# A change to a kernel

A Trainium2 kernel in raw Bass for eight cores. Each change is traced through the code before it is run; then its result is given, and at the end why.

## The inputs

From the reference program:

~~~python
D_MODEL = 1024
BATCH = 1
SEQ = 1024
DEPTH = 1
MIX_WIDTH = D_MODEL
ATTN_WIDTH = MIX_WIDTH // 2
POOL_WIDTH = MIX_WIDTH - ATTN_WIDTH
N_DIFF_HEADS = 4
DIFF_HEAD_DIM = ATTN_WIDTH // N_DIFF_HEADS // 2
DIFF_V_DIM = 2 * DIFF_HEAD_DIM
POOL_WINDOWS = (2, 4, 8, 16)
N_POOL_GROUPS = len(POOL_WINDOWS)
POOL_GROUP_DIM = POOL_WIDTH // N_POOL_GROUPS
IN_WIDTH = 3 * ATTN_WIDTH + POOL_WIDTH
FF_MULTIPLE = 256
D_FF = ((8 * D_MODEL + 3 * FF_MULTIPLE - 1) // (3 * FF_MULTIPLE)) * FF_MULTIPLE
Q_BLOCK = 128
NORM_EPS = 1e-5
kernel_name = "hymba_diffattn_multiscale_pool_block"
_drawn_inputs = setup_inputs
def setup_inputs(seed: int = 0) -> dict:
    key = jax.random.key(seed)
    ks = jax.random.split(key, 14)
    f32 = jnp.float32
    def nrm(k, shape, fan_in):
        return jax.random.normal(k, shape, f32) * (fan_in ** -0.5)
    def gain(k, shape):
        return 1.0 + 0.02 * jax.random.normal(k, shape, f32)
    return {
        "x": jax.random.normal(ks[0], (BATCH, SEQ, D_MODEL), f32),
        "norm1_g": gain(ks[1], (DEPTH, D_MODEL)),
        "w_in": nrm(ks[2], (DEPTH, D_MODEL, IN_WIDTH), D_MODEL),
        "lam_qk": 0.1 * jax.random.normal(ks[3], (DEPTH, 4, DIFF_HEAD_DIM), f32),
        "subln_g": gain(ks[4], (DEPTH, DIFF_V_DIM)),
        "pool_w": nrm(ks[5], (DEPTH, N_POOL_GROUPS, POOL_GROUP_DIM, POOL_GROUP_DIM), POOL_GROUP_DIM),
        "pool_scale": gain(ks[6], (DEPTH, POOL_WIDTH)),
        "w_out": nrm(ks[7], (DEPTH, MIX_WIDTH, D_MODEL), MIX_WIDTH),
        "norm2_g": gain(ks[8], (DEPTH, D_MODEL)),
        "w_gate": nrm(ks[9], (DEPTH, D_MODEL, D_FF), D_MODEL),
        "w_up": nrm(ks[10], (DEPTH, D_MODEL, D_FF), D_MODEL),
        "w_down": nrm(ks[11], (DEPTH, D_FF, D_MODEL), D_FF),
        "final_g": gain(ks[12], (D_MODEL,)),
    }
def setup_inputs(seed=0):
    import zlib
    import numpy as np
    out = dict(_drawn_inputs(seed))
    spreads = {}
    factors = {'lam_qk': 8.0, 'subln_g': 5.884, 'pool_scale': 5.288, 'norm2_g': 5.004, 'final_g': 2.894}
    for name, (base, spread) in spreads.items():
        noise = np.random.default_rng([zlib.crc32(name.encode()), seed]).standard_normal(out[name].shape)
        drawn = base * np.exp(spread * noise) if base else spread * noise
        out[name] = __import__('jax').numpy.asarray(drawn.astype(out[name].dtype))
    for name, factor in factors.items():
        out[name] = (out[name] * factor).astype(out[name].dtype)
    return out
~~~

## The kernel

This version passes the check below. Parts that the changes do not touch are left out, as marked.

~~~python
import math
from contextlib import ExitStack
import numpy as np
import concourse.bass as bass
from concourse import mybir
F32 = mybir.dt.float32
F32R = mybir.dt.float32r
ALU = mybir.AluOpType
ACT = mybir.ActivationFunctionType
CORES = 8
P = 128
BANK = 512
KIB = 1024
SEQ = D = 1024
HD = 64
H = G = 4
FF = 2816
NT = SEQ // P
KD = D // P
HALF = SEQ // 2
ATTN = H * P
POOL_WINDOWS = (2, 4, 8, 16)
NORM_EPS = 1e-5
LAMBDA_INIT = 0.8 - 0.6 * math.exp(-0.3 * 0)
SCALE = HD ** -0.5
MASKED = -1.0e30
HIGHEST = 3.0e38
DMA_SCRATCH = 1024
RUNS = 4
RUN = P // RUNS
STRETCH = SEQ // RUNS
HALO = max(POOL_WINDOWS)
SEEN = HALO + RUN
OWN = RUNS * SEEN
OTILE = OWN // 2
SPLIT = 6
FC = 256
NCH = FF // FC
FB = FC // P
GU_SLOTS, DN_SLOTS, DN_HIGH = 5, 4, 3
def hybrid_block(nc, x_all, x_first, x_cols, x_own, x_res, w_q, w_k012, w_k3, w_v, w_u, w_out, w_gu, w_dn, g1_col, g2, gf, lam,
                 subln_col, pool_w, pscale_col, q_pos, inv_count, out):
    with ExitStack() as ctx:
        def sem(name):
            return ctx.enter_context(nc.semaphore(name))
        def at(name, offset, shape, dt=F32):
            return nc.alloc_sbuf_tensor_at(name, [P, *shape], dt, offset=offset)
        RA = 2 * KIB
        RB = RA + 64 * KIB
        RC = RB + 64 * KIB
        RD = RC + 32 * KIB
        RE = RD + 28 * KIB
        RF = RE + 16 * KIB
# ... lines 54 to 89 left out
        x2 = at("x2", RD + 24 * KIB, [D])
# ... lines 91 to 96 left out
        h2n = at("h2n", RE, [D])
        h2T_hi = at("h2T_hi", RE + 4 * KIB, [KD, P], F32R)
        h2T_lo = at("h2T_lo", RE + 8 * KIB, [KD, P], F32R)
        y_out = at("y_out", RE + 12 * KIB, [D])
        mask = at("mask", RF, [SEQ])
        g2_row = at("g2_row", RF, [D])
        gf_row = at("gf_row", RF, [D])
        rs_row = at("rs_row", RF + 4 * KIB, [SEQ])
        counts = at("counts", RF + 4 * KIB, [P])
# ... lines 106 to 110 left out
        ident = at("ident", RF + 14 * KIB, [P])
        small = [RF + 14 * KIB + 512]
        def tiny(name, n):
            offset, small[0] = small[0], small[0] + 32 * -(-n // 8)
            return at(name, offset, [n])
        g1c, pscale, sub_gain = tiny("g1c", KD), tiny("pscale", G), tiny("sub_gain", 2)
        qpos, mhalf = tiny("qpos", 2), tiny("mhalf", NT)
        lam_sum, lam_exp, neg_lam = tiny("lam_sum", 2), tiny("lam_exp", 2), tiny("neg_lam", 2)
        ones, rs_o = tiny("ones", 2), tiny("rs_o", OWN)
# ... lines 120 to 124 left out
        ss_2, ms_2, rs_2 = tiny("ss_2", 2), tiny("ms_2", 2), tiny("rs_2", 2)
        ss_3, ms_3, rs_3 = tiny("ss_3", 3), tiny("ms_3", 3), tiny("rs_3", 2)
        gu_at = [RC, RB, RB + 16 * KIB, RA, RA + 16 * KIB]
        dn_at = [RB + 56 * KIB, RB + 48 * KIB, RA + 32 * KIB, RA + 40 * KIB]
        gu_hi_at = [RB + 32 * KIB, RD]
        dn_hi_at = [RD + 16 * KIB, RA + 48 * KIB, RA + 56 * KIB]
        gu_raw = [at(f"gu_raw{i}", o, [KD, 2 * FC]) for i, o in enumerate(gu_at)]
# ... lines 132 to 136 left out
        PS = ctx.enter_context(nc.psum_tensor("PS", [P, 8, BANK], F32))
        def bank(b):
            return PS[:, b, :]
        K_BANK = {(0, 0): 0, (0, 1): 1, (1, 0): 2, (1, 1): 3, (2, 0): 4, (2, 1): 5, (3, 0): 4, (3, 1): 5}
        SX_BANK, SO_BANK, RS_BANK, S_BANK, T_BANK = 7, 6, 7, 0, 6
        Q_BANK = (7, 6, 7, 6)
        U_BANK = (4, 5, 0, 2)
        Y_BANK, AT_BANK, A_BANK, H2_BANK, GU_BANK, FT_BANK = 7, 6, 2, 6, 2, 4
        WARM_BANK = 7
        def sum_col(t, n=1):
            return bank(SX_BANK)[:, t:t + n] if t < 4 else bank(SO_BANK)[:, 2 + t:2 + t + n]
        def k_done(h, half):
            return 2 * h + half + 1
        WK_PARTS = (slice(0, 1), slice(1, 2), slice(2, 4), slice(4, 6), slice(6, 8))
        WK_PART_OF = (0, 1, 2, 2, 3, 3, 4, 4)
        WK3 = len(WK_PARTS)
        WO_PARTS = (slice(4, 6), slice(0, 2), slice(2, 4), slice(6, 8))
        WO_AFTER = {0: (0,), 2: (1, 2), 4: (3,), 6: ()}
        OUT_PARTS = (slice(0, 640), slice(640, D))
        LAST_PARTS = (slice(0, HALF), slice(HALF, HALF + 256), slice(HALF + 256, D))
        LAST_BANKS = (0, 6, 7)
        def last_product(i):
            return bank(LAST_BANKS[i])[:, 0:LAST_PARTS[i].stop - LAST_PARTS[i].start]
        def runs(ap):
            return ap.rearrange("p (r n) -> p r n", r=RUNS)
        def u_cols(g):
            return slice(HALO - POOL_WINDOWS[g], SEEN)
# ... lines 164 to 171 left out
        x2_here, g2_here, gf_here = sem("x2_here"), sem("g2_here"), sem("gf_here")
# ... lines 173 to 186 left out
        s_mm, s_read, exp_done, att_ready = sem("s_mm"), sem("s_read"), sem("exp_done"), sem("att_ready")
# ... lines 188 to 190 left out
        sq_a, sq_a_v, ms_a_ready, pow_a, an_ready, at_mm, at_hi, at_lo = (
            sem("sq_a"), sem("sq_a_v"), sem("ms_a_ready"), sem("pow_a"), sem("an_ready"), sem("at_mm"), sem("at_hi"), sem("at_lo"))
        wo_hi, wo_lo, o_mm = sem("wo_hi"), sem("wo_lo"), sem("o_mm")
        x2_ready, sq_2, pow_2, h2_ready = sem("x2_ready"), sem("sq_2"), sem("pow_2"), sem("h2_ready")
        h2_mm, h2_hi, h2_lo = sem("h2_mm"), sem("h2_hi"), sem("h2_lo")
        gu_hi, gu_lo, dn_hi, dn_lo = sem("gu_hi"), sem("gu_lo"), sem("dn_hi"), sem("dn_lo")
        gu_mm, silu_done, gated_ready, ft_mm, act_hi_ready, act_lo_ready = (
            sem("gu_mm"), sem("silu_done"), sem("gated_ready"), sem("ft_mm"), sem("act_hi_ready"), sem("act_lo_ready"))
        d_mm, right_sum, y_sum, y_gain, sq_3, pow_3, out_done = (
            sem("d_mm"), sem("right_sum"), sem("y_sum"), sem("y_gain"), sem("sq_3"), sem("pow_3"), sem("out_done"))
        y_ready = [sem(f"y_ready{i}") for i in range(2)]
        def halves(i):
            return slice(i * HALF, (i + 1) * HALF)
        def block_cols(i):
            return slice(i * P, (i + 1) * P)
        def xt_part(n):
            return (0, halves(n)) if n < 2 else (n - 1, slice(0, SEQ))
        block = ctx.enter_context(nc.Block())
        @block.sync
        def _(sp):
            def load_xt(n):
                k, cols = xt_part(n)
                sp.dma_start(xT_raw[:, k, cols], x_first[n] if k == 0 else x_cols[k - 1]).then_inc(xt_here[n], 16)
            def load_wk(i):
                ks = WK_PARTS[i]
                sp.dma_start(wk_raw[:, ks, :], w_k012[ks].rearrange("k p n -> p k n")).then_inc(wk_here[i], 16)
            def load_x(t):
                sp.dma_start(xn[:, :, t, :], x_all[t * P:(t + 1) * P, :].rearrange("p (i n) -> p i n", i=2)).then_inc(x_here[t], 16)
            def load_wq(h):
                sp.dma_start(wq[:, h, :, :], w_q[h]).then_inc(wq_here[h], 16)
# ... lines 221 to 226 left out
            for i in range(2, 5):
                load_wk(i)
                load_xt(2 * i - 1)
                load_xt(2 * i)
            sp.dma_start(xo[:, :, :], x_own).then_inc(xo_here, 16)
            load_wq(0)
            sp.dma_start(qpos[:, 0:1], q_pos).then_inc(qpos_here, 16)
            load_wq(1)
            sp.dma_start(lam_in[:, :, :], lam).then_inc(consts_here, 16)
            sp.dma_start(sub_gain[:, 1:2], subln_col).then_inc(consts_here, 16)
            sp.dma_start(wk3_raw[:, :, :], w_k3).then_inc(wk_here[WK3], 16)
            for t in range(4):
                load_x(t)
# ... lines 240 to 242 left out
                load_x(t)
            sp.dma_start(inv_cnt[:, :, :], inv_count).then_inc(inv_here, 16)
            sp.dma_start(pscale[:, :], pscale_col).then_inc(pool_here, 16)
            sp.dma_start(pw[:, :, :], pool_w).then_inc(pool_here, 16)
            for g in range(G):
                sp.wait_ge(q_mm, g + 1)
                sp.dma_start(wu[g][:, :, :], w_u[g]).then_inc(wu_here[g], 16)
            sp.wait_ge(k_mm, 2 * H)
            for t in range(SPLIT, NT):
                load_x(t)
            def load_wo(i):
                sp.dma_start(wo_raw[:, WO_PARTS[i], :], w_out[WO_PARTS[i].start // 2]).then_inc(wo_here[i], 16)
            def load_wv(i):
                ks = slice(2 * i, 2 * i + 2)
                sp.wait_ge(u_mm, i + 1)
                sp.dma_start(wv[:, ks, :], w_v[i]).then_inc(wv_here[i], 16)
            load_wo(0)
            for i in range(4):
# ... lines 261 to 263 left out
            load_wo(3)
            def load_gu(c):
                if c >= GU_SLOTS:
                    sp.wait_ge(gu_mm, c - GU_SLOTS + 1)
                for i in range(2):
                    ks = slice(4 * i, 4 * i + 4)
                    sp.dma_start(gu_raw[c % GU_SLOTS][:, ks, :], w_gu[c, i]).then_inc(gu_here[c % GU_SLOTS][i], 16)
            def load_dn(c):
                if c >= DN_SLOTS:
                    sp.wait_ge(d_mm, c - DN_SLOTS + 1)
                sp.dma_start(dn_raw[c % DN_SLOTS][:, :, :], w_dn[c]).then_inc(dn_here[c % DN_SLOTS], 16)
            sp.wait_ge(s_read, 2 * H)
            sp.dma_start(g2_row[:, :], g2).then_inc(g2_here, 16)
            sp.wait_ge(t_mm, 2 * H)
            load_gu(0)
            sp.wait_ge(y_mm, 1)
            load_dn(0)
            sp.wait_ge(z_mm, KD // 2)
            load_gu(1)
            sp.wait_ge(z_mm, KD)
            sp.dma_start(x2[:, :], x_res).then_inc(x2_here, 16)
            load_gu(2)
            load_dn(1)
            sp.wait_ge(o_mm, 2)
            for c in range(2, NCH):
                if c + 1 < NCH:
                    load_gu(c + 1)
                load_dn(c)
                if c == 2:
                    sp.wait_ge(h2_ready, 2)
                    sp.dma_start(gf_row[:, :], gf).then_inc(gf_here, 16)
            sp.wait_ge(y_ready[0], 1)
            sp.dma_start(out[:, OUT_PARTS[0]], y_out[:, OUT_PARTS[0]]).then_inc(out_done, 16)
            sp.wait_ge(out_done, 32)
        @block.gpsimd
        def _(gp):
            chain = [0]
            def link(ins):
                chain[0] += 1
                ins.then_inc(poolc, 1)
                gp.wait_ge(poolc, chain[0])
            nc.gpsimd.iota(counts[:, :], pattern=[[37, P]], base=1, channel_multiplier=61,
                           allow_small_or_imprecise_dtypes=True).then_inc(counts_set, 1)
            link(nc.gpsimd.memset(ident[:, :], 0.0))
            nc.gpsimd.affine_select(out=ident[:, :], in_=ident[:, :], compare_op=ALU.not_equal, fill=1.0,
                                    base=0, pattern=[[-1, P]], channel_multiplier=1).then_inc(ident_set, 1)
            nc.gpsimd.memset(ones[:, :], 1.0).then_inc(ones_set, 1)
            nc.gpsimd.iota(kpos[:, :], pattern=[[1, SEQ]], base=0, channel_multiplier=0,
                           allow_small_or_imprecise_dtypes=True).then_inc(kpos_set, 1)
            nc.gpsimd.memset(mhalf[:, :], -0.5).then_inc(mhalf_set, 1)
            gp.wait_ge(mhalf_set, 1)
            def root_x(i):
                ts = slice(4 * i, 4 * i + 4)
                gp.wait_ge(ms_x_ready, i + 1)
                nc.gpsimd.tensor_tensor(rs_x[:, ts], ms_x[:, ts], mhalf[:, 0:4], ALU.pow).then_inc(pow_x, 1)
            root_x(0)
            root_x(1)
            gp.wait_ge(ms_o_ready, 1)
            nc.gpsimd.tensor_tensor(rs_c[0:OTILE, :], ms_o[0:OTILE, :], mhalf[0:OTILE, 0:2], ALU.pow).then_inc(pow_o, 1)
            gp.wait_ge(ms_a_ready, 1)
            nc.gpsimd.tensor_tensor(sc_a[:, :], ms_a[:, :], mhalf[:, 0:H], ALU.pow).then_inc(pow_a, 1)
            def root_parts(parts, ready, ss, ms, rs, done):
                gp.wait_ge(ready, 1)
                link(nc.gpsimd.tensor_scalar(ms[:, 0:1], ss[:, 0:1], NORM_EPS, None, ALU.add))
                for i in range(1, parts):
                    gp.wait_ge(ready, i + 1)
                    link(nc.gpsimd.tensor_tensor(ms[:, i:i + 1], ms[:, i - 1:i], ss[:, i:i + 1], ALU.add))
                nc.gpsimd.tensor_tensor(rs[:, 0:1], ms[:, parts - 1:parts], mhalf[:, 0:1], ALU.pow).then_inc(done, 1)
            root_parts(2, sq_2, ss_2, ms_2, rs_2, pow_2)
            root_parts(len(LAST_PARTS), sq_3, ss_3, ms_3, rs_3, pow_3)
        @block.scalar
        def _(act):
            nc.scalar.preload_act_table_set("natural_log_exp_and_others")
            def high_wk(i):
                ks = WK_PARTS[i]
                act.wait_ge(wk_here[i], 16)
                nc.scalar.copy(wk_high[:, ks, :], wk_raw[:, ks, :]).then_inc(wk_hi, 1)
            def high_wk3():
                act.wait_ge(wk_here[WK3], 16)
                nc.scalar.copy(wk3_high[:, :, :], wk3_raw[:, :, :]).then_inc(wk_hi, 1)
            def high_xt(n):
                k, cols = xt_part(n)
                act.wait_ge(xt_here[n], 16)
                nc.scalar.activation(xT_hi[:, k, cols], xT_raw[:, k, cols], ACT.Copy, scale=g1c[:, k:k + 1]).then_inc(xt_hi, 1)
            def square_xt(k):
                nc.scalar.activation(sq[k][:, :], xT_raw[:, k, :], ACT.Square).then_inc(sq_x, 1)
            def high_h(t):
                act.wait_ge(x_here[t], 16)
                act.wait_ge(pow_x, t // 4 + 1)
                nc.scalar.activation(xn_hi[:, :, t, :], xn[:, :, t, :], ACT.Copy, scale=rs_x[:, t:t + 1]).then_inc(hn_hi, 1)
            def late_h(t):
                act.wait_ge(x_here[t], 16)
                act.wait_ge(pow_x, t // 4 + 1)
                nc.scalar.activation(xn[:, :, t, :], xn[:, :, t, :], ACT.Copy, scale=rs_x[:, t:t + 1]).then_inc(hn_late, 1)
            def copy_rs(i):
                act.wait_ge(rs_mm, i + 1)
                nc.scalar.copy(rs_row[:, halves(i)], bank(RS_BANK)).then_inc(rs_row_ready, 1)
            def copy_rs_own():
                act.wait_ge(ro_mm, 1)
                nc.scalar.copy(rs_o[:, :], bank(SO_BANK)[:, 0:OWN]).then_inc(rs_o_ready, 1)
            def exps(h):
                for r in range(2):
                    i = 2 * h + r
                    act.wait_ge(s_read, i + 1)
                    nc.scalar.activation(prob[:, h % 2, r, :], prob[:, h % 2, r, :], ACT.Exp, bias=nbias[:, i:i + 1],
                                         scale=-1.0, accum_out=lsum[:, i:i + 1]).then_inc(exp_done, 1)
# ... lines 370 to 379 left out
            def high_y():
                act.wait_ge(y_mm, 1)
                act.wait_ge(pool_here, 32)
                for g in range(G):
                    nc.scalar.activation(mix_hi[:, H + g, :], bank(Y_BANK)[:, block_cols(g)], ACT.Copy,
                                         scale=pscale[:, g:g + 1]).then_inc(y_hi, 1)
# ... lines 386 to 434 left out
            def high_wo(i):
                act.wait_ge(wo_here[i], 16)
                if i == 3:
                    act.wait_ge(y_mm, 1)
                nc.scalar.copy(wo_high[:, WO_PARTS[i], :], wo_raw[:, WO_PARTS[i], :]).then_inc(wo_hi, 1)
            def high_gu(c, i):
                ks = slice(4 * i, 4 * i + 4)
                act.wait_ge(gu_here[c % GU_SLOTS][i], 16 * (c // GU_SLOTS + 1))
                if c < 2:
                    act.wait_ge(z_mm, KD // 2 if (c, i) == (0, 0) else KD)
                else:
                    act.wait_ge(gu_mm, c - 1)
                nc.scalar.copy(gu_high[c % 2][:, ks, :], gu_raw[c % GU_SLOTS][:, ks, :]).then_inc(gu_hi, 1)
# ... lines 448 to 457 left out
            def high_dn(c):
                act.wait_ge(dn_here[c % DN_SLOTS], 16 * (c // DN_SLOTS + 1))
                if c == 0:
                    act.wait_ge(z_mm, KD)
                elif c < DN_HIGH:
                    act.wait_ge(o_mm, 2)
                else:
                    act.wait_ge(d_mm, c - DN_HIGH + 1)
                nc.scalar.copy(dn_high[c % DN_HIGH][:, :, :], dn_raw[c % DN_SLOTS][:, :, :]).then_inc(dn_hi, 1)
            high_gu(0, 1)
            act.wait_ge(a_mm, 1)
            for h in range(2):
                nc.scalar.activation(a_n[:, h, :], bank(A_BANK + h)[:, 0:P], ACT.Square,
                                     accum_out=ss_a[:, h:h + 1]).then_inc(sq_a, 1)
            high_gu(1, 0)
            act.wait_ge(at_mm, 1)
            nc.scalar.activation(mix_hi[:, 0:H, :], bank(AT_BANK).rearrange("p (h c) -> p h c", c=P), ACT.Copy,
                                 scale=sub_gain[:, 0:1]).then_inc(at_hi, 1)
            high_gu(1, 1)
            def high_h2(i):
                act.wait_ge(h2_mm, i + 1)
                nc.scalar.copy(h2T_hi[:, 4 * i:4 * i + 4, :],
                               bank(H2_BANK + i).rearrange("p (n c) -> p n c", c=P)).then_inc(h2_hi, 1)
            def square_x2(i):
                act.wait_ge(x2_ready, i + 1)
                nc.scalar.activation(y_out[:, halves(i)], x2[:, halves(i)], ACT.Square, scale=D ** -0.5,
                                     accum_out=ss_2[:, i:i + 1]).then_inc(sq_2, 1)
            high_h2(0)
            square_x2(0)
            square_x2(1)
            high_h2(1)
            high_dn(0)
            act.wait_ge(pow_2, 1)
            def silu(c):
                act.wait_ge(gu_mm, c + 1)
                if c >= 2:
                    act.wait_ge(gated_ready, c - 1)
                nc.scalar.activation(silu_g[:, c % 2, :], bank(GU_BANK + c % 2)[:, 0:FC], ACT.Silu,
                                     scale=rs_2[:, 0:1]).then_inc(silu_done, 1)
            def high_act(c):
                act.wait_ge(ft_mm, c + 1)
                if c >= 2:
                    act.wait_ge(d_mm, c - 1)
                nc.scalar.copy(act_hi[:, c % 2, :], bank(FT_BANK + c % 2)[:, 0:FC]).then_inc(act_hi_ready, 1)
            for c in range(NCH):
                silu(c)
# ... lines 504 to 508 left out
                if c + 1 < NCH:
                    high_dn(c + 1)
            high_act(NCH - 1)
            for i, cols in enumerate(LAST_PARTS):
                act.wait_ge(y_sum, i + 1)
                nc.scalar.activation(h2n[:, cols], x2[:, cols], ACT.Square, scale=D ** -0.5,
                                     accum_out=ss_3[:, i:i + 1]).then_inc(sq_3, 1)
            act.wait_ge(pow_3, 1)
            act.wait_ge(y_gain, len(LAST_PARTS))
            nc.scalar.activation(y_out[:, OUT_PARTS[1]], y_out[:, OUT_PARTS[1]], ACT.Copy, scale=rs_3[:, 0:1]).then_inc(y_ready[1], 1)
            act.wait_ge(y_ready[1], 1)
            nc.scalar.dma_start(out[:, OUT_PARTS[1]], y_out[:, OUT_PARTS[1]]).then_inc(out_done, 16)
        @block.vector
        def _(ve):
            chain = [0]
            def link(ins):
                chain[0] += 1
                ins.then_inc(dvec, 1)
                ve.wait_ge(dvec, chain[0])
            def low_wk(i):
                ks = WK_PARTS[i]
                ve.wait_ge(wk_hi, i + 1)
                nc.vector.tensor_tensor(wk_low[:, ks, :], wk_raw[:, ks, :], wk_high[:, ks, :].bitcast(F32),
                                        ALU.subtract).then_inc(wk_lo, 1)
            def low_wk3():
                ve.wait_ge(wk_hi, WK3 + 1)
                nc.vector.tensor_tensor(wk3_low[:, :, :], wk3_raw[:, :, :], wk3_high[:, :, :].bitcast(F32),
                                        ALU.subtract).then_inc(wk_lo, 1)
# ... lines 537 to 544 left out
            def low_h(t):
                ve.wait_ge(hn_hi, t + 1)
                nc.vector.scalar_tensor_tensor(out=xn_lo[:, :, t, :], in0=xn[:, :, t, :], scalar=rs_x[:, t:t + 1],
                                               in1=xn_hi[:, :, t, :].bitcast(F32), op0=ALU.mult,
                                               op1=ALU.subtract).then_inc(hn_lo, 1)
            def add_squares(k):
                ve.wait_ge(sq_x, k + 1)
                if k > 1:
                    ve.wait_ge(sum_x, k - 1)
                nc.vector.tensor_tensor(sq[0][:, :], sq[0][:, :], sq[k][:, :], ALU.add).then_inc(sum_x, 1)
            def scaled_kt(h, half):
                ve.wait_ge(k_mm, k_done(h, 1 if h == 2 else half))
                ve.wait_ge(rs_row_ready, half + 1)
                nc.vector.tensor_tensor(kT[h, half][:, :], bank(K_BANK[h, half]), rs_row[:, halves(half)],
                                        ALU.mult).then_inc(kt_ready, 1)
            def scaled_q(first, last):
                ve.wait_ge(q_mm, last + 1)
                ve.wait_ge(rs_o_ready, 1)
                for h in range(first, last + 1):
                    nc.vector.tensor_tensor(runs(qT[:, h, :]), runs(bank(Q_BANK[h])[:, block_cols(h)]),
                                            runs(rs_o[:, :])[:, :, HALO:SEEN], ALU.mult).then_inc(qt_ready, 1)
            def scaled_u(g):
                ve.wait_ge(u_mm, g + 1)
                b, i = divmod(g, 2)
                seen = u_cols(g)
                nc.vector.tensor_tensor(runs(uT[b][:, i, :])[:, :, seen], runs(bank(U_BANK[g])[:, 0:OWN])[:, :, seen],
                                        runs(rs_o[:, :])[:, :, seen], ALU.mult).then_inc(u_ready, 1)
# ... lines 572 to 607 left out
            def low_t(h):
                for b in range(2):
                    n = min(SPLIT - 4 * b, 4)
                    ve.wait_ge(t_hi, 3 * h + (3 if b else 1))
                    blocks = bank(T_BANK + b).rearrange("p (n c) -> p n c", c=P)[:, 0:n, :]
                    nc.vector.tensor_tensor(attT_lo[:, 4 * b:4 * b + n, h, :], blocks,
                                            attT_hi[:, 4 * b:4 * b + n, h, :].bitcast(F32), ALU.subtract).then_inc(t_lo, 1)
# ... lines 615 to 641 left out
            def mean_squares(i):
                ve.wait_ge(sx_mm, i + 1)
                if i == 1:
                    ve.wait_ge(so_mm, 1)
                nc.vector.tensor_scalar(ms_x[:, 4 * i:4 * i + 4], sum_col(4 * i, 4), 1.0 / D, NORM_EPS, ALU.mult,
                                        ALU.add).then_inc(ms_x_ready, 1)
# ... lines 648 to 704 left out
            def low_wo(i):
                ve.wait_ge(wo_hi, i + 1)
                nc.vector.tensor_tensor(wo_low[:, WO_PARTS[i], :], wo_raw[:, WO_PARTS[i], :],
                                        wo_high[:, WO_PARTS[i], :].bitcast(F32), ALU.subtract).then_inc(wo_lo, 1)
            def low_gu(c, i):
                ks = slice(4 * i, 4 * i + 4)
                ve.wait_ge(gu_hi, 2 * c + i + 1)
                nc.vector.tensor_tensor(gu_low[c % GU_SLOTS][:, ks, :], gu_raw[c % GU_SLOTS][:, ks, :],
                                        gu_high[c % 2][:, ks, :].bitcast(F32), ALU.subtract).then_inc(gu_lo, 1)
            def low_y():
                ve.wait_ge(y_hi, G)
                for g in range(G):
                    nc.vector.scalar_tensor_tensor(out=mix_lo[:, H + g, :], in0=bank(Y_BANK)[:, block_cols(g)],
                                                   scalar=pscale[:, g:g + 1], in1=mix_hi[:, H + g, :].bitcast(F32),
                                                   op0=ALU.mult, op1=ALU.subtract).then_inc(y_lo, 1)
# ... lines 720 to 741 left out
            nc.vector.scalar_tensor_tensor(out=ms_a[:, :], in0=ss_a[:, :], scalar=1.0 / P, in1=eps_l[:, :], op0=ALU.mult,
                                           op1=ALU.add).then_inc(ms_a_ready, 1)
            ve.wait_ge(pow_a, 1)
            for h in range(H):
                nc.vector.tensor_scalar(a_n[:, h, :], bank(A_BANK + h)[:, 0:P] if h < 2 else a_n[:, h, :], sc_a[:, h:h + 1], None,
                                        ALU.mult).then_inc(an_ready, 1)
            low_gu(0, 1)
            ve.wait_ge(at_hi, 1)
            nc.vector.scalar_tensor_tensor(out=mix_lo[:, 0:H, :], in0=bank(AT_BANK).rearrange("p (h c) -> p h c", c=P),
                                           scalar=sub_gain[:, 0:1], in1=mix_hi[:, 0:H, :].bitcast(F32), op0=ALU.mult,
                                           op1=ALU.subtract).then_inc(at_lo, 1)
            ve.wait_ge(x2_here, 16)
            ve.wait_ge(g2_here, 16)
            def residual(i):
                ve.wait_ge(o_mm, i + 1)
                nc.vector.tensor_tensor(x2[:, halves(i)], bank(i), x2[:, halves(i)], ALU.add).then_inc(x2_ready, 1)
                ve.wait_ge(x2_ready, i + 1)
                nc.vector.tensor_tensor(h2n[:, halves(i)], x2[:, halves(i)], g2_row[:, halves(i)], ALU.mult).then_inc(h2_ready, 1)
            def low_h2(i):
                ve.wait_ge(h2_hi, i + 1)
                nc.vector.tensor_tensor(h2T_lo[:, 4 * i:4 * i + 4, :], bank(H2_BANK + i).rearrange("p (n c) -> p n c", c=P),
                                        h2T_hi[:, 4 * i:4 * i + 4, :].bitcast(F32), ALU.subtract).then_inc(h2_lo, 1)
            low_gu(1, 0)
            residual(0)
            residual(1)
            for i in range(2):
                low_h2(i)
            low_gu(1, 1)
            def low_dn(c):
                ve.wait_ge(dn_hi, c + 1)
                nc.vector.tensor_tensor(dn_low[c % DN_SLOTS][:, :, :], dn_raw[c % DN_SLOTS][:, :, :],
                                        dn_high[c % DN_HIGH][:, :, :].bitcast(F32), ALU.subtract).then_inc(dn_lo, 1)
            low_dn(0)
            ve.wait_ge(pow_2, 1)
            def low_act(c):
                ve.wait_ge(act_hi_ready, c + 1)
                nc.vector.tensor_tensor(act_lo[:, c % 2, :], bank(FT_BANK + c % 2)[:, 0:FC], act_hi[:, c % 2, :].bitcast(F32),
                                        ALU.subtract).then_inc(act_lo_ready, 1)
            for c in range(NCH):
                ve.wait_ge(silu_done, c + 1)
# ... lines 782 to 793 left out
            low_act(NCH - 1)
            ve.wait_ge(gf_here, 16)
            def last_sum(i):
                ve.wait_ge(d_mm, NCH + i)
                if i == 1:
                    ve.wait_ge(right_sum, 1)
                cols = LAST_PARTS[i]
                nc.vector.tensor_tensor(x2[:, cols], last_product(i), x2[:, cols], ALU.add).then_inc(y_sum, 1)
            def last_gain(i):
                ve.wait_ge(y_sum, i + 1)
                cols = LAST_PARTS[i]
                nc.vector.tensor_tensor(y_out[:, cols], x2[:, cols], gf_row[:, cols], ALU.mult).then_inc(y_gain, 1)
            ve.wait_ge(d_mm, NCH - 1)
            nc.vector.tensor_tensor(x2[:, halves(1)], bank(1), x2[:, halves(1)], ALU.add).then_inc(right_sum, 1)
            last_sum(0)
            last_sum(1)
            last_sum(2)
            last_gain(0)
            last_gain(1)
            last_gain(2)
            ve.wait_ge(y_gain, 2)
            ve.wait_ge(pow_3, 1)
            nc.vector.tensor_scalar(y_out[:, OUT_PARTS[0]], y_out[:, OUT_PARTS[0]], rs_3[:, 0:1], None, ALU.mult).then_inc(y_ready[0], 1)
        @block.tensor
        def _(pe):
            def three(dst, a_hi, a_lo, b_hi, b_lo, start, stop):
                nc.tensor.matmul(dst, a_hi, b_hi, start=start, stop=False)
                nc.tensor.matmul(dst, a_hi, b_lo, start=False, stop=False)
                return nc.tensor.matmul(dst, a_lo, b_hi, start=False, stop=stop)
            def two_halves(banks, a_hi, a_lo, b_hi, b_lo, start, stop):
                for a, b, first, last in ((a_hi, b_hi, start, (False, False)), (a_hi, b_lo, False, (False, False)),
                                         (a_lo, b_hi, False, stop)):
                    mm = [nc.tensor.matmul(bank(banks + i), a, b[:, halves(i)], start=first, stop=last[i]) for i in range(2)]
                return mm
            def keep_warm(n, b=WARM_BANK):
                for _ in range(n):
                    nc.tensor.matmul(bank(b)[:, 0:P], dense[:, :], dense[:, :], start=True, stop=True)
            def own_sums():
                pe.wait_ge(sum_o, 1)
                pe.wait_ge(ones_set, 1)
                for a in range(2):
                    mm = nc.tensor.matmul(bank(SO_BANK)[0:OTILE, a:a + 1], xo_sq[:, 0, a * OTILE:(a + 1) * OTILE], ones[:, 0:1],
                                          start=True, stop=True)
                mm.then_inc(so_mm, 1)
            def spread_own():
                pe.wait_ge(pow_o, 1)
                for a in range(2):
                    tr = nc.tensor.transpose(bank(SO_BANK)[:, a * OTILE:(a + 1) * OTILE], rs_c[0:OTILE, a:a + 1].to_broadcast([OTILE, P]),
                                             ident[0:OTILE, 0:OTILE])
                tr.then_inc(ro_mm, 1)
            six = [(h, half) for h in range(3) for half in range(2)]
            def first_step():
                for half in range(2):
                    pe.wait_ge(wk_hi, 1)
                    pe.wait_ge(xt_hi, half + 1)
                    for h in range(3):
                        nc.tensor.matmul(bank(K_BANK[h, half]), wk_high[:, 0, block_cols(h)], xT_hi[:, 0, halves(half)],
                                         start=True, stop=False)
                pe.wait_ge(wk_lo, 1)
                for h, half in six:
                    nc.tensor.matmul(bank(K_BANK[h, half]), wk_low[:, 0, block_cols(h)], xT_hi[:, 0, halves(half)],
                                     start=False, stop=False)
                pe.wait_ge(xt_lo, 2)
                for h, half in six:
                    nc.tensor.matmul(bank(K_BANK[h, half]), wk_high[:, 0, block_cols(h)], xT_lo[0][:, halves(half)],
                                     start=False, stop=False)
            def high_step(k):
                pe.wait_ge(wk_lo, WK_PART_OF[k] + 1)
                pe.wait_ge(xt_hi, k + 2)
                for h, half in six:
                    nc.tensor.matmul(bank(K_BANK[h, half]), wk_high[:, k, block_cols(h)], xT_hi[:, k, halves(half)],
                                     start=False, stop=False)
                    nc.tensor.matmul(bank(K_BANK[h, half]), wk_low[:, k, block_cols(h)], xT_hi[:, k, halves(half)],
                                     start=False, stop=False)
            def low_step(k):
                pe.wait_ge(xt_lo, k + 2)
                for h, half in six:
                    mm = nc.tensor.matmul(bank(K_BANK[h, half]), wk_high[:, k, block_cols(h)], xT_lo[k][:, halves(half)],
                                          start=False, stop=k == KD - 1)
                    if k == KD - 1:
                        mm.then_inc(k_mm, 1)
            def row_sums(i):
                pe.wait_ge(sum_x, KD - 1)
                pe.wait_ge(ones_set, 1)
                for t in range(4 * i, 4 * i + 4):
                    mm = nc.tensor.matmul(sum_col(t), sq[0][:, block_cols(t)], ones[:, 0:1], start=True, stop=True)
                mm.then_inc(sx_mm, 1)
# ... lines 881 to 932 left out
            def pool_in(g, first=0, last=KD):
                seen = u_cols(g)
                pe.wait_ge(wu_here[g], 16)
                if g >= 2:
                    pe.wait_ge(s_read, 2 * H)
                dst = runs(bank(U_BANK[g])[:, 0:OWN])[:, :, seen]
                for k in range(first, last):
# ... lines 940 to 943 left out
            def pool_out():
                pe.wait_ge(res_ready, G)
                pe.wait_ge(pool_here, 32)
                for g in range(G):
                    mm = nc.tensor.matmul(bank(Y_BANK)[:, block_cols(g)], pw[:, g, :], resid[:, g, :], start=True, stop=True)
                mm.then_inc(y_mm, 1)
            pe.wait_ge(dense_set, 1)
            keep_warm(16)
            first_step()
            for k in range(1, KD - 2):
                high_step(k)
# ... lines 955 to 989 left out
            def z_copied(d):
                pe.wait_ge(z_odd if d % 2 else z_even, d // 2 + 1)
# ... lines 992 to 1032 left out
            def out_project(e, i, start, stop):
                return three(bank(i), mix_hi[:, e, :], mix_lo[:, e, :], wo_high[:, e, halves(i)], wo_low[:, e, halves(i)],
                             start, stop)
            def out_pool(e):
                for i in range(2):
                    out_project(e, i, e == H, False)
# ... lines 1039 to 1045 left out
            for h in range(H):
                tr = nc.tensor.transpose(bank(AT_BANK)[:, block_cols(h)], a_n[:, h, :], ident[:, :])
            tr.then_inc(at_mm, 1)
            out_pool(KD - 1)
            pe.wait_ge(at_hi, 1)
# ... lines 1051 to 1055 left out
                mm = nc.tensor.matmul(bank(0), mix_lo[:, e, :], wo_high[:, e, halves(0)], start=False, stop=e == H - 1)
            mm.then_inc(o_mm, 1)
            def transpose_h2(i):
                pe.wait_ge(h2_ready, i + 1)
                if i == 0:
                    pe.wait_ge(at_lo, 1)
                for k in range(4):
                    tr = nc.tensor.transpose(bank(H2_BANK + i)[:, block_cols(k)], h2n[:, block_cols(4 * i + k)], ident[:, :])
                tr.then_inc(h2_mm, 1)
            def gate_up(c):
                if c >= 2:
                    pe.wait_ge(gated_ready, c - 1)
                for k in range(KD):
                    if k % 4 == 0:
                        pe.wait_ge(gu_lo, 2 * c + k // 4 + 1)
                    mm = three(bank(GU_BANK + c % 2), h2T_hi[:, k, :], h2T_lo[:, k, :], gu_high[c % 2][:, k, :],
                               gu_low[c % GU_SLOTS][:, k, :], k == 0, k == KD - 1)
                mm.then_inc(gu_mm, 1)
            def first_gate_up():
                dst = bank(GU_BANK)
                for i in range(2):
                    ks = range(4 * i, 4 * i + 4)
                    pe.wait_ge(h2_hi, i + 1)
                    pe.wait_ge(gu_lo, i + 1)
                    for k in ks:
                        nc.tensor.matmul(dst, h2T_hi[:, k, :], gu_high[0][:, k, :], start=k == 0, stop=False)
                        nc.tensor.matmul(dst, h2T_hi[:, k, :], gu_low[0][:, k, :], start=False, stop=False)
                    if i == 0:
                        transpose_h2(1)
                    pe.wait_ge(h2_lo, i + 1)
                    for k in ks:
                        mm = nc.tensor.matmul(dst, h2T_lo[:, k, :], gu_high[0][:, k, :], start=False, stop=k == KD - 1)
                mm.then_inc(gu_mm, 1)
            def transpose_act(c):
                pe.wait_ge(gated_ready, c + 1)
                if c >= 2:
                    pe.wait_ge(act_lo_ready, c - 1)
                for f in range(FB):
                    tr = nc.tensor.transpose(bank(FT_BANK + c % 2)[:, block_cols(f)], gated[:, c % 2, block_cols(f)], ident[:, :])
                tr.then_inc(ft_mm, 1)
            def down(c):
                pe.wait_ge(act_lo_ready, c + 1)
# ... lines 1098 to 1110 left out
                                       i > 0 and f == 0, f == FB - 1)
                        mm.then_inc(d_mm, 1)
            for e in range(H):
                if e == H - 1:
                    transpose_h2(0)
                mm = out_project(e, 1, False, e == H - 1)
            mm.then_inc(o_mm, 1)
# ... lines 1118 to 1126 left out
def kernel(x, norm1_g, w_in, lam_qk, subln_g, pool_w, pool_scale, w_out, norm2_g, w_gate, w_up, w_down, final_g):
    import concourse.bacc as bacc
    from concourse.bass_utils import run_bass_kernel_spmd
    def lay(a):
        return np.ascontiguousarray(np.asarray(a, dtype=np.float32))
    def by_rows(w):
        return lay(w.reshape(KD, P, -1).transpose(1, 0, 2))
    def by_block(w):
        return lay(w.reshape(KD, P, H, P).transpose(2, 1, 0, 3))
    def in_pieces(w, n):
        return lay(w.reshape(KD // n, n, P, -1).transpose(0, 2, 1, 3))
    def spread(a):
        return lay(np.broadcast_to(a, (P, *a.shape[1:])))
# ... lines 1140 to 1142 left out
    shared = {
# ... lines 1144 to 1152 left out
        "w_gu": lay(np.concatenate([gate, up], axis=4)),
        "w_dn": lay(lay(w_down)[0].reshape(NCH, FB, P, D).transpose(0, 2, 1, 3)),
        "g1_col": lay(lay(norm1_g).reshape(KD, P).T),
        "g2": spread(lay(norm2_g).reshape(1, D)),
        "gf": spread(lay(final_g).reshape(1, D)),
        "lam": spread(lay(lam_qk).reshape(1, 4, HD)),
        "subln_col": lay(subln_g).reshape(P, 1),
        "pool_w": lay(lay(pool_w)[0].transpose(1, 0, 2)),
        "pscale_col": lay(lay(pool_scale).reshape(G, P).T),
    }
    order = ["x_all", "x_first", "x_cols", "x_own", "x_res", "w_q", "w_k012", "w_k3", "w_v", "w_u", "w_out", "w_gu", "w_dn", "g1_col", "g2", "gf", "lam",
             "subln_col", "pool_w", "pscale_col", "q_pos", "inv_count"]
    halo_rows = np.concatenate([np.zeros((HALO, D), np.float32), rows])
    maps, places = [], []
# ... lines 1167 to 1179 left out
    args = [nc.dram_tensor(name, list(maps[0][name].shape), F32, kind="ExternalInput").ap() for name in order]
    out = nc.dram_tensor("out_rows", [P, D], F32, kind="ExternalOutput").ap()
# ... lines 1182 to 1188 left out
~~~

## The check

Each version is built for the chip and then run in the instruction-level simulator with its race detector on. The run must end, and the outputs must be finite and agree with the reference within bounds. A version can fail by a data race, a semaphore race, a deadlock, NaN or inf, wrong values, a read of memory that it has not written, or a refusal by the build. The simulator fills memory that was never written with NaN and refuses most reads of bytes that still belong to an earlier tile.

## Change 1, to the kernel above

~~~diff
--- before.py
+++ after.py
@@ -37,8 +37,8 @@
 FC = 256
 NCH = FF // FC
 FB = FC // P
-GU_SLOTS, DN_SLOTS, DN_HIGH = 5, 4, 3
-def hybrid_block(nc, x_all, x_first, x_cols, x_own, x_res, w_q, w_k012, w_k3, w_v, w_u, w_out, w_gu, w_dn, g1_col, g2, gf, lam,
+GU_SLOTS, DN_SLOTS, DN_HIGH = 5, 5, 3
+def hybrid_block(nc, x_all, x_first, x_cols, x_own, x_res, w_q, w_k012, w_k3, w_v, w_u, w_out, w_gu, w_dn, g1_col, g2_col, gf, lam,
                  subln_col, pool_w, pscale_col, q_pos, inv_count, out):
     with ExitStack() as ctx:
         def sem(name):
@@ -99,7 +99,6 @@
         h2T_lo = at("h2T_lo", RE + 8 * KIB, [KD, P], F32R)
         y_out = at("y_out", RE + 12 * KIB, [D])
         mask = at("mask", RF, [SEQ])
-        g2_row = at("g2_row", RF, [D])
         gf_row = at("gf_row", RF, [D])
         rs_row = at("rs_row", RF + 4 * KIB, [SEQ])
         counts = at("counts", RF + 4 * KIB, [P])
@@ -113,6 +112,7 @@
         def tiny(name, n):
             offset, small[0] = small[0], small[0] + 32 * -(-n // 8)
             return at(name, offset, [n])
+        g2c = tiny("g2c", KD)
         g1c, pscale, sub_gain = tiny("g1c", KD), tiny("pscale", G), tiny("sub_gain", 2)
         qpos, mhalf = tiny("qpos", 2), tiny("mhalf", NT)
         lam_sum, lam_exp, neg_lam = tiny("lam_sum", 2), tiny("lam_exp", 2), tiny("neg_lam", 2)
@@ -125,7 +125,7 @@
         ss_2, ms_2, rs_2 = tiny("ss_2", 2), tiny("ms_2", 2), tiny("rs_2", 2)
         ss_3, ms_3, rs_3 = tiny("ss_3", 3), tiny("ms_3", 3), tiny("rs_3", 2)
         gu_at = [RC, RB, RB + 16 * KIB, RA, RA + 16 * KIB]
-        dn_at = [RB + 56 * KIB, RB + 48 * KIB, RA + 32 * KIB, RA + 40 * KIB]
+        dn_at = [RB + 56 * KIB, RB + 48 * KIB, RC + 24 * KIB, RA + 32 * KIB, RA + 40 * KIB]
         gu_hi_at = [RB + 32 * KIB, RD]
         dn_hi_at = [RD + 16 * KIB, RA + 48 * KIB, RA + 56 * KIB]
         gu_raw = [at(f"gu_raw{i}", o, [KD, 2 * FC]) for i, o in enumerate(gu_at)]
@@ -191,13 +191,14 @@
         sq_a, sq_a_v, ms_a_ready, pow_a, an_ready, at_mm, at_hi, at_lo = (
             sem("sq_a"), sem("sq_a_v"), sem("ms_a_ready"), sem("pow_a"), sem("an_ready"), sem("at_mm"), sem("at_hi"), sem("at_lo"))
         wo_hi, wo_lo, o_mm = sem("wo_hi"), sem("wo_lo"), sem("o_mm")
-        x2_ready, sq_2, pow_2, h2_ready = sem("x2_ready"), sem("sq_2"), sem("pow_2"), sem("h2_ready")
+        x2_ready, sq_2, pow_2 = sem("x2_ready"), sem("sq_2"), sem("pow_2")
         h2_mm, h2_hi, h2_lo = sem("h2_mm"), sem("h2_hi"), sem("h2_lo")
         gu_hi, gu_lo, dn_hi, dn_lo = sem("gu_hi"), sem("gu_lo"), sem("dn_hi"), sem("dn_lo")
         gu_mm, silu_done, gated_ready, ft_mm, act_hi_ready, act_lo_ready = (
             sem("gu_mm"), sem("silu_done"), sem("gated_ready"), sem("ft_mm"), sem("act_hi_ready"), sem("act_lo_ready"))
         d_mm, right_sum, y_sum, y_gain, sq_3, pow_3, out_done = (
             sem("d_mm"), sem("right_sum"), sem("y_sum"), sem("y_gain"), sem("sq_3"), sem("pow_3"), sem("out_done"))
+        two_sums, sq_3v, three_sums = sem("two_sums"), sem("sq_3v"), sem("three_sums")
         y_ready = [sem(f"y_ready{i}") for i in range(2)]
         def halves(i):
             return slice(i * HALF, (i + 1) * HALF)
@@ -243,6 +244,7 @@
                 load_x(t)
             sp.dma_start(inv_cnt[:, :, :], inv_count).then_inc(inv_here, 16)
             sp.dma_start(pscale[:, :], pscale_col).then_inc(pool_here, 16)
+            sp.dma_start(g2c[:, :], g2_col).then_inc(g2_here, 16)
             sp.dma_start(pw[:, :, :], pool_w).then_inc(pool_here, 16)
             for g in range(G):
                 sp.wait_ge(q_mm, g + 1)
@@ -272,26 +274,24 @@
                 if c >= DN_SLOTS:
                     sp.wait_ge(d_mm, c - DN_SLOTS + 1)
                 sp.dma_start(dn_raw[c % DN_SLOTS][:, :, :], w_dn[c]).then_inc(dn_here[c % DN_SLOTS], 16)
-            sp.wait_ge(s_read, 2 * H)
-            sp.dma_start(g2_row[:, :], g2).then_inc(g2_here, 16)
             sp.wait_ge(t_mm, 2 * H)
             load_gu(0)
             sp.wait_ge(y_mm, 1)
             load_dn(0)
             sp.wait_ge(z_mm, KD // 2)
             load_gu(1)
+            sp.wait_ge(s_read, 2 * H)
+            sp.dma_start(gf_row[:, :], gf).then_inc(gf_here, 16)
             sp.wait_ge(z_mm, KD)
             sp.dma_start(x2[:, :], x_res).then_inc(x2_here, 16)
             load_gu(2)
             load_dn(1)
+            sp.wait_ge(at_mm, 1)
+            load_dn(2)
             sp.wait_ge(o_mm, 2)
-            for c in range(2, NCH):
-                if c + 1 < NCH:
-                    load_gu(c + 1)
+            for c in range(3, NCH):
+                load_gu(c)
                 load_dn(c)
-                if c == 2:
-                    sp.wait_ge(h2_ready, 2)
-                    sp.dma_start(gf_row[:, :], gf).then_inc(gf_here, 16)
             sp.wait_ge(y_ready[0], 1)
             sp.dma_start(out[:, OUT_PARTS[0]], y_out[:, OUT_PARTS[0]]).then_inc(out_done, 16)
             sp.wait_ge(out_done, 32)
@@ -330,7 +330,12 @@
                     link(nc.gpsimd.tensor_tensor(ms[:, i:i + 1], ms[:, i - 1:i], ss[:, i:i + 1], ALU.add))
                 nc.gpsimd.tensor_tensor(rs[:, 0:1], ms[:, parts - 1:parts], mhalf[:, 0:1], ALU.pow).then_inc(done, 1)
             root_parts(2, sq_2, ss_2, ms_2, rs_2, pow_2)
-            root_parts(len(LAST_PARTS), sq_3, ss_3, ms_3, rs_3, pow_3)
+            gp.wait_ge(sq_3, 1)
+            link(nc.gpsimd.tensor_scalar(ms_3[:, 0:1], ss_3[:, 0:1], NORM_EPS, None, ALU.add))
+            gp.wait_ge(sq_3, 2)
+            nc.gpsimd.tensor_tensor(ms_3[:, 1:2], ms_3[:, 0:1], ss_3[:, 1:2], ALU.add).then_inc(two_sums, 1)
+            gp.wait_ge(three_sums, 1)
+            nc.gpsimd.tensor_tensor(rs_3[:, 0:1], ms_3[:, 2:3], mhalf[:, 0:1], ALU.pow).then_inc(pow_3, 1)
         @block.scalar
         def _(act):
             nc.scalar.preload_act_table_set("natural_log_exp_and_others")
@@ -476,8 +481,11 @@
             high_gu(1, 1)
             def high_h2(i):
                 act.wait_ge(h2_mm, i + 1)
-                nc.scalar.copy(h2T_hi[:, 4 * i:4 * i + 4, :],
-                               bank(H2_BANK + i).rearrange("p (n c) -> p n c", c=P)).then_inc(h2_hi, 1)
+                act.wait_ge(g2_here, 16)
+                for j in range(4):
+                    k = 4 * i + j
+                    nc.scalar.activation(h2T_hi[:, k, :], bank(H2_BANK + i)[:, block_cols(j)], ACT.Copy,
+                                         scale=g2c[:, k:k + 1]).then_inc(h2_hi, 1)
             def square_x2(i):
                 act.wait_ge(x2_ready, i + 1)
                 nc.scalar.activation(y_out[:, halves(i)], x2[:, halves(i)], ACT.Square, scale=D ** -0.5,
@@ -509,7 +517,7 @@
                 if c + 1 < NCH:
                     high_dn(c + 1)
             high_act(NCH - 1)
-            for i, cols in enumerate(LAST_PARTS):
+            for i, cols in enumerate(LAST_PARTS[:2]):
                 act.wait_ge(y_sum, i + 1)
                 nc.scalar.activation(h2n[:, cols], x2[:, cols], ACT.Square, scale=D ** -0.5,
                                      accum_out=ss_3[:, i:i + 1]).then_inc(sq_3, 1)
@@ -751,20 +759,20 @@
                                            scalar=sub_gain[:, 0:1], in1=mix_hi[:, 0:H, :].bitcast(F32), op0=ALU.mult,
                                            op1=ALU.subtract).then_inc(at_lo, 1)
             ve.wait_ge(x2_here, 16)
-            ve.wait_ge(g2_here, 16)
             def residual(i):
                 ve.wait_ge(o_mm, i + 1)
                 nc.vector.tensor_tensor(x2[:, halves(i)], bank(i), x2[:, halves(i)], ALU.add).then_inc(x2_ready, 1)
-                ve.wait_ge(x2_ready, i + 1)
-                nc.vector.tensor_tensor(h2n[:, halves(i)], x2[:, halves(i)], g2_row[:, halves(i)], ALU.mult).then_inc(h2_ready, 1)
             def low_h2(i):
-                ve.wait_ge(h2_hi, i + 1)
-                nc.vector.tensor_tensor(h2T_lo[:, 4 * i:4 * i + 4, :], bank(H2_BANK + i).rearrange("p (n c) -> p n c", c=P),
-                                        h2T_hi[:, 4 * i:4 * i + 4, :].bitcast(F32), ALU.subtract).then_inc(h2_lo, 1)
+                ve.wait_ge(g2_here, 16)
+                for j in range(4):
+                    k = 4 * i + j
+                    ve.wait_ge(h2_hi, k + 1)
+                    nc.vector.scalar_tensor_tensor(out=h2T_lo[:, k, :], in0=bank(H2_BANK + i)[:, block_cols(j)],
+                                                   scalar=g2c[:, k:k + 1], in1=h2T_hi[:, k, :].bitcast(F32), op0=ALU.mult,
+                                                   op1=ALU.subtract).then_inc(h2_lo, 1)
             low_gu(1, 0)
-            residual(0)
-            residual(1)
             for i in range(2):
+                residual(i)
                 low_h2(i)
             low_gu(1, 1)
             def low_dn(c):
@@ -806,10 +814,17 @@
             ve.wait_ge(d_mm, NCH - 1)
             nc.vector.tensor_tensor(x2[:, halves(1)], bank(1), x2[:, halves(1)], ALU.add).then_inc(right_sum, 1)
             last_sum(0)
+            last_gain(0)
             last_sum(1)
+            last_gain(1)
             last_sum(2)
-            last_gain(0)
-            last_gain(1)
+            cols = LAST_PARTS[2]
+            ve.wait_ge(y_sum, 3)
+            nc.vector.tensor_tensor_reduce(out=h2n[:, cols], in0=x2[:, cols], in1=x2[:, cols], scale=1.0 / D, scalar=0.0,
+                                           op0=ALU.mult, op1=ALU.add, accum_out=ss_3[:, 2:3]).then_inc(sq_3v, 1)
+            ve.wait_ge(sq_3v, 1)
+            ve.wait_ge(two_sums, 1)
+            nc.vector.tensor_tensor(ms_3[:, 2:3], ms_3[:, 1:2], ss_3[:, 2:3], ALU.add).then_inc(three_sums, 1)
             last_gain(2)
             ve.wait_ge(y_gain, 2)
             ve.wait_ge(pow_3, 1)
@@ -948,7 +963,7 @@
                     mm = nc.tensor.matmul(bank(Y_BANK)[:, block_cols(g)], pw[:, g, :], resid[:, g, :], start=True, stop=True)
                 mm.then_inc(y_mm, 1)
             pe.wait_ge(dense_set, 1)
-            keep_warm(16)
+            keep_warm(12)
             first_step()
             for k in range(1, KD - 2):
                 high_step(k)
@@ -1056,11 +1071,11 @@
                 mm = nc.tensor.matmul(bank(0), mix_lo[:, e, :], wo_high[:, e, halves(0)], start=False, stop=e == H - 1)
             mm.then_inc(o_mm, 1)
             def transpose_h2(i):
-                pe.wait_ge(h2_ready, i + 1)
+                pe.wait_ge(x2_ready, i + 1)
                 if i == 0:
                     pe.wait_ge(at_lo, 1)
                 for k in range(4):
-                    tr = nc.tensor.transpose(bank(H2_BANK + i)[:, block_cols(k)], h2n[:, block_cols(4 * i + k)], ident[:, :])
+                    tr = nc.tensor.transpose(bank(H2_BANK + i)[:, block_cols(k)], x2[:, block_cols(4 * i + k)], ident[:, :])
                 tr.then_inc(h2_mm, 1)
             def gate_up(c):
                 if c >= 2:
@@ -1075,15 +1090,15 @@
                 dst = bank(GU_BANK)
                 for i in range(2):
                     ks = range(4 * i, 4 * i + 4)
-                    pe.wait_ge(h2_hi, i + 1)
                     pe.wait_ge(gu_lo, i + 1)
                     for k in ks:
+                        pe.wait_ge(h2_hi, k + 1)
                         nc.tensor.matmul(dst, h2T_hi[:, k, :], gu_high[0][:, k, :], start=k == 0, stop=False)
                         nc.tensor.matmul(dst, h2T_hi[:, k, :], gu_low[0][:, k, :], start=False, stop=False)
                     if i == 0:
                         transpose_h2(1)
-                    pe.wait_ge(h2_lo, i + 1)
                     for k in ks:
+                        pe.wait_ge(h2_lo, k + 1)
                         mm = nc.tensor.matmul(dst, h2T_lo[:, k, :], gu_high[0][:, k, :], start=False, stop=k == KD - 1)
                 mm.then_inc(gu_mm, 1)
             def transpose_act(c):
@@ -1111,7 +1126,7 @@
                                        i > 0 and f == 0, f == FB - 1)
                         mm.then_inc(d_mm, 1)
             for e in range(H):
-                if e == H - 1:
+                if e == H - 2:
                     transpose_h2(0)
                 mm = out_project(e, 1, False, e == H - 1)
             mm.then_inc(o_mm, 1)
@@ -1153,14 +1168,14 @@
         "w_gu": lay(np.concatenate([gate, up], axis=4)),
         "w_dn": lay(lay(w_down)[0].reshape(NCH, FB, P, D).transpose(0, 2, 1, 3)),
         "g1_col": lay(lay(norm1_g).reshape(KD, P).T),
-        "g2": spread(lay(norm2_g).reshape(1, D)),
+        "g2_col": lay(lay(norm2_g).reshape(KD, P).T),
         "gf": spread(lay(final_g).reshape(1, D)),
         "lam": spread(lay(lam_qk).reshape(1, 4, HD)),
         "subln_col": lay(subln_g).reshape(P, 1),
         "pool_w": lay(lay(pool_w)[0].transpose(1, 0, 2)),
         "pscale_col": lay(lay(pool_scale).reshape(G, P).T),
     }
-    order = ["x_all", "x_first", "x_cols", "x_own", "x_res", "w_q", "w_k012", "w_k3", "w_v", "w_u", "w_out", "w_gu", "w_dn", "g1_col", "g2", "gf", "lam",
+    order = ["x_all", "x_first", "x_cols", "x_own", "x_res", "w_q", "w_k012", "w_k3", "w_v", "w_u", "w_out", "w_gu", "w_dn", "g1_col", "g2_col", "gf", "lam",
              "subln_col", "pool_w", "pscale_col", "q_pos", "inv_count"]
     halo_rows = np.concatenate([np.zeros((HALO, D), np.float32), rows])
     maps, places = [], []
~~~

### Trace

1. The diff, in order.
- `DN_SLOTS` 4→5, with a fifth 8 KiB buffer at `RC+24K` as slot 2.
- `g2_row` becomes `g2c`, [P,8].
- `h2_ready` goes; `two_sums`, `sq_3v` and `three_sums` arrive.
- SP: `g2c` loads early, `gf_row` after `s_read`, `load_dn(2)` after `at_mm`; the load loop is rewritten.
- Pool: the last root is unrolled.
- ACT: `high_h2` does four scaled copies per bank (6, 7); the last squares cover two parts.
- DVE: `residual` and `low_h2` interleave, with `low_h2` per block; the tail is reordered with a `tensor_tensor_reduce`.
- PE: `keep_warm(12)`; transposes read `x2`; per-k waits; `transpose_h2(0)` one product earlier.
- Host: `g2_col`.

2. Slots. `dn_raw` is [2,1024] fp32, 8 KiB, so slot 2 is RC+24K to RC+32K. `gu_raw0` is [8,512] fp32, 16 KiB, ending at RC+16K, so these two do not meet. Chunk 5 reuses slot 0 after `d_mm` ≥ 1, and chunk 10 after `d_mm` ≥ 6. Each means that the previous user's `down` has finished. `dn_here[c % 5]` reaches 16, 32, 48 for c = 0, 5, 10, matching `16 * (c // DN_SLOTS + 1)`. The lists sized from these constants, and the other tenants of RC+16K to RC+32K, are in lines left out. Whether RC+24K is dead at `at_mm` ≥ 1 cannot be settled here.

3. Load loop. Before, gu 3..10 and dn 2..10 followed `o_mm` ≥ 2. Now dn 2 comes earlier and c = 3..10 loads both. Can SP block a load that PE needs? `load_gu(6)` stands behind `load_dn(5)`, which waits for `down(0)`. That product needs gu 0 and dn 0, loaded long before. At c = 10 the waits are `gu_mm` ≥ 6 and `d_mm` ≥ 6, both of older chunks. No cycle appears.

4. Gain rows. `gf_row` takes the bytes at RF that `g2_row` took, under the same `s_read` ≥ 2*H that covered `mask`. DVE still waits for `gf_here`. `g2c` costs 32 bytes in `tiny`; its single DMA gives `g2_here` = 16, awaited by ACT and by DVE before use. After the transpose a partition is a feature within block k, so `g2_col = reshape(KD, P).T` read as `g2c[:, k:k+1]` is the right gain.

5. Deadlock around the second norm. PE sends `o_mm` 1; DVE's `residual(0)` gives `x2_ready` 1. At e = 2 PE runs `transpose_h2(0)`, which needs only that and `at_lo`. ACT's `high_h2(0)` follows and DVE's `low_h2(0)` proceeds. PE finishes e = 2, 3 and gives `o_mm` 2 independently; then `residual(1)` gives `x2_ready` 2, which releases ACT's `square_x2(1)` and PE's `transpose_h2(1)`. `low_h2(1)` follows `high_h2(1)`. `h2_hi` and `h2_lo` both reach 8, matching the waits at k+1. The chain ends.

6. Data of that stage. `x2` is next written by `right_sum`, after `d_mm` ≥ NCH-1, so the transposes have finished reading it. Bank 6 is overwritten only after `at_lo`, whose producer itself waited for `at_hi`. ACT's Copy takes a [P,1] scale as `high_xt` does. `scalar_tensor_tensor` has one PSUM tensor, so the one-PSUM-input limit holds.

7. Now the two readers of banks 6 and 7. ACT runs, for j = 0..3, a read of `bank(H2_BANK + i)[:, block_cols(j)]` with `.then_inc(h2_hi, 1)`. DVE runs `ve.wait_ge(h2_hi, k + 1)` and reads the same block. What keeps ACT's block j+1 away from DVE's block j? Trip i = 0, j = 0: `h2_hi` = 1 releases DVE on bank 6, columns 0:128. ACT's next instruction reads bank 6, columns 128:256, and its waits (`h2_mm` ≥ 1, `g2_here` ≥ 16) are already met. Nothing makes ACT wait for `h2_lo`. Middle trip k = 2: DVE reads columns 256:384 while ACT may read 384:512. Only k = 3 is separated, as ACT has no further block. Bank 7 repeats this at k = 4..6.

8. Does it matter that both are reads of disjoint columns? The Trainium skill's PSUM page counts ScalarE-read against VectorE-read on one bank and quadrant as a `PSUM_COLLISION`, disjoint columns included, with wrong data returned. All 128 partitions are used, so every quadrant is shared. In contrast the removed code had one ACT copy of the whole bank before DVE's read, and `low_y` keeps its readers apart with `ve.wait_ge(y_hi, G)`. Thus a real unordered bank conflict has been introduced at six block pairs. Whether the detector reports pairs of reads is not shown by the printed code.

9. `first_gate_up`: each k waits for `h2_hi` k+1 before its high products and `h2_lo` k+1 before its low ones. `start` is only at k == 0 and all go to bank 2, while the interposed transposes go to bank 7. The accumulation stays intact.

10. Tail sums. ACT fills `ss_3[0]` and `ss_3[1]`; Pool links `ms_3[0]` and sends `two_sums` with `ms_3[1]`. DVE waits for `sq_3v` and `two_sums` and writes `ms_3[2]`; Pool waits for `three_sums` and takes the root. Each producer has its own wait. `scale=1.0 / D` agrees with ACT's squared `D ** -0.5`. ACT writes `h2n` 0:768 and DVE 768:1024, disjoint. `y_gain` ≥ 2 covers columns 0:768, enough for 0:640; ACT waits for all three. Order holds throughout.

11. `keep_warm(12)` only drops scratch products. Pool's `pow` operands are SBUF tinies and `mhalf` is set long before.

12. Weighing. Semaphore counts, cycles and values close on the printed lines. The open places are the unseen tenants of RC+24K and the unordered ACT and DVE reads of banks 6 and 7. The second is certain from the printed code and is a conflict by the chip's rule. The forecast is a bank conflict, met first in bank 6 between `high_h2(0)` block 1 and `low_h2(0)` block 0, with real doubt because a detector may consider only pairs that include a write.

Verdict before the run: it fails with a data race (chance of passing: 48 in 100).

### Result

The version failed with a data race.

~~~text
PsumBankConflict: PSUM bank conflict (core 0): DVE READ(PS) and the earlier Activation READ(PS) both use PSUM bank 6, partitions 0-31, and nothing orders them: the earlier instruction is Activation instruction #87 and engine DVE is only synchronized with Activation instructions through #84.
Prior Instruction I-502 : ACT Activation out=[dt.float32r@h2T_hi_117_set+384:[[1024, 128], [1, 128]]] in=[dt.float32@PS_set+3456:[[4096, 128], [1, 128]], 0, dt.float32@g2c_130_set+3:[[8, 128], [1, 1]], 0] func=ActivationFunctionType.Copy  update:S[h2_hi]++1
Current Instruction I-967 : DVE TensorScalarPtr wait:S[h2_hi]>=1 out=[dt.float32r@h2T_lo_118_set:[[1024, 128], [1, 128]]] in=[dt.float32@PS_set+3072:[[4096, 128], [1, 128]], dt.float32@g2c_130_set:[[8, 128], [1, 1]], dt.float32@h2T_hi_117_set:[[1024, 128], [1, 128]]] op0=AluOpType.mult reverse0=False op1=AluOpType.subtract reverse1=False apply_transpose=False is_tensor_scalar_addr=False is_scalar_tensor_tensor=True is_tensor_tensor_scan=False negate_second_output=False  update:S[h2_lo]++1
~~~

## Trying a fix

Step 7 found this: DVE I-967 reads bank 6 from 3072 (block 0) on `h2_hi` >= 1, while Activation #87 (I-502) reads from 3456 (block 3) and only #84 is ordered. `low_h2(i)` must await all four copies of its bank; bank 7 too.

~~~diff
--- before.py
+++ after.py
@@ -767,5 +767,5 @@
                 for j in range(4):
                     k = 4 * i + j
-                    ve.wait_ge(h2_hi, k + 1)
+                    ve.wait_ge(h2_hi, 4 * i + 4)
                     nc.vector.scalar_tensor_tensor(out=h2T_lo[:, k, :], in0=bank(H2_BANK + i)[:, block_cols(j)],
                                                    scalar=g2c[:, k:k + 1], in1=h2T_hi[:, k, :].bitcast(F32), op0=ALU.mult,
~~~

Counts 4 and 8 put all ACT reads of banks 6 and 7 before the DVE reads of the same bank. No cycle follows: `high_h2(0)` never waits for `h2_lo`, and PE issues `transpose_h2(1)` before its first wait for `h2_lo`, so count 8 arrives. The remaining risk is a fault hidden behind this one, in the reordered tail or the left-out tenants of RC+24K. A pass is the likelier outcome. Chance of passing: 86 in 100.

The patched version passed the check.

The pass confirms that bank-wide waits cure the fault in banks 6 and 7; the patched version was not run on a chip. It gives up the overlap of DVE's residue reads with ACT's later copies from the same bank; PE's per-block `h2_hi` waits stay. "only #84 is ordered" holds only among the four copies from bank 6, #84 to #87: DVE is synchronized "through #84", so the earlier Activation instructions are ordered too. Making each ACT copy wait for DVE's preceding `h2_lo` would be another place to mend.

## Why change 1 failed

The rule that decides the case is the one on the Trainium skill's PSUM page: two engines touching one bank and 32-partition quadrant need an order between them, reads against reads included. The earlier kernel was protected by its single ACT copy of the whole bank before `ve.wait_ge(h2_hi, i + 1)`. A chip would be exposed too: the page measured ScalarE and VectorE reads colliding at disjoint columns, with wrong data and error 1004.

The trace in hindsight. Steps 7 and 8 decided it: the block-by-block `h2_hi` release, no ACT wait on `h2_lo`, and the read-read collision rule.

Step 7 holds. Step 8 is false at "at six block pairs", which counts only neighbouring blocks: with block j on DVE and every later ACT block open, each bank has 3 + 2 + 1 = 6 pairs, so 12 in all. Step 12 expected ACT's block 1 to be met first; the message names a later block.

The result settles the doubt whether read pairs are reported: they are. Step 2 left the tenants of `RC+24K` to unprinted lines; the patched version keeps that slot, and its pass clears it in the simulator only.

To carry over. When one engine's read of a whole PSUM bank is split into signalled pieces, check whether another engine, released by an early piece, can touch that bank and quadrant while the first engine still has pieces to read, even if both only read disjoint columns.
